# A change to a kernel

A Trainium2 kernel in raw Bass. Each change is traced through the code before it is run; then its result is given, and at the end why.

## The inputs

From the reference program:

~~~python
D_MODEL = 1024
BATCH = 1
SEQ = 512
DEPTH = 1
MIX_WIDTH = D_MODEL
MOBA_WIDTH = MIX_WIDTH // 2
MOBA_HEAD_DIM = 64
MOBA_HEADS = MOBA_WIDTH // MOBA_HEAD_DIM
MOBA_BLOCK = 256
MOBA_TOPK = 3
QUERY_CHUNK = 128
GDN_WIDTH = MIX_WIDTH - MOBA_WIDTH
GDN_HEAD_DIM = 128
GDN_HEADS = GDN_WIDTH // GDN_HEAD_DIM
GDN_CONV = 4
GDN_CHUNK = 64
IN_SPLITS = (MOBA_WIDTH,) * 4 + (GDN_WIDTH,) * 4 + (GDN_HEADS, GDN_HEADS)
IN_WIDTH = sum(IN_SPLITS)
RMS_EPS = 1e-6
NEG_INF = -1e30
CHUNK = 64
EPS = 1e-6
LRU_WIDTH = D_MODEL
LRU_HEADS = 8
LRU_HEAD_DIM = LRU_WIDTH // LRU_HEADS
LRU_CONV = 4
LRU_C = 8.0
CONV_WIDTH = D_MODEL
CONV_GROUPS = 8
CONV_K = 3
N_BRANCHES = 2
IN_COLS = 2 * LRU_WIDTH + 3 * CONV_WIDTH + N_BRANCHES * D_MODEL
PEER_HEADS = 8
PEER_NKEYS = 128
PEER_N = PEER_NKEYS * PEER_NKEYS
PEER_DKEY = 256
PEER_HALF = PEER_DKEY // 2
PEER_TOPK = 16
PEER_BLOCK = 128
_drawn_inputs = setup_inputs
def setup_inputs(seed=0):
    out = dict(first_inputs(seed))
    for name, value in second_inputs(seed + 1).items():
        if name != "x":
            out[name + "_2"] = value
    return out
def setup_inputs(seed=0):
    import zlib
    import numpy as np
    out = dict(_drawn_inputs(seed))
    spreads = {}
    factors = {'norm1_g_2': 2.831,
     'conv_a_b_2': 15.427,
     'b_a_2': 64.0,
     'b_x_2': 64.0,
     'norm2_g_2': 26.392,
     'final_g_2': 8.077}
    for name, (base, spread) in spreads.items():
        noise = np.random.default_rng([zlib.crc32(name.encode()), seed]).standard_normal(out[name].shape)
        drawn = base * np.exp(spread * noise) if base else spread * noise
        out[name] = __import__('jax').numpy.asarray(drawn.astype(out[name].dtype))
    for name, factor in factors.items():
        out[name] = (out[name] * factor).astype(out[name].dtype)
    return out
~~~

## The kernel

This version passes the check below. Parts that the changes do not touch are left out, as marked.

~~~python
from contextlib import ExitStack
import concourse.bass as bass
from concourse import mybir
F32 = mybir.dt.float32
F32R = mybir.dt.float32r
BF16 = mybir.dt.bfloat16
U32 = mybir.dt.uint32
ALU = mybir.AluOpType
ACT = mybir.ActivationFunctionType
AX_X = mybir.AxisListType.X
P = 128
T = 512
TT = T // P
D = 1024
DC = D // P
# ... lines 16 to 20 left out
PROJ = 32
Z_FROM = 24
G_HEADS = 4
G_CONV = 4
BA = 2 * G_HEADS
LEVELS = 7
SEC = 256
L_HEADS = 8
PEER_HEADS, NKEYS, TOPK = 8, 128, 16
EXPERT_TILES = NKEYS
# ... lines 31 to 35 left out
COLS, _at = {}, 0
for _name, _n in (("norm_pre", 8), ("norm1", 8), ("norm2", 8), ("conv", 48), ("conv_a", 32),
                  ("conv_a_b", 8), ("b_a", 8), ("b_x", 8), ("conv_b", 24), ("lam", 8)):
    COLS[_name] = (_at, _n)
    _at += _n
NCOLS = _at
COLS_A = COLS["conv_a"][0]
class Chain:
    def __init__(self, eng, sem, i=None, per=0, done=0):
        self.eng, self.sem, self.i, self.per, self.n, self.done = eng, sem, i, per, 0, done
    def value(self):
        return self.done + self.n if self.i is None else self.i * self.per + (self.done + self.n)
    def add(self, ins):
        self.n += 1
        ins.then_inc(self.sem, 1)
    def wait(self):
        self.eng.wait_ge(self.sem, self.value())
# ... lines 53 to 55 left out
    def end(self):
        assert self.i is None or self.n == self.per, (self.n, self.per)
def after(count):
    return count + 1
class Kit:
    def __init__(self, nc, ctx):
        self.nc, self.ctx, self.used = nc, ctx, []
    def sb(self, name, shape, dt=F32, ctx=None, side=None):
        return (ctx or self.ctx).enter_context(self.nc.sbuf_tensor(name, shape, dt, side=side))
    def sem(self, name):
        self.used.append(self.nc.alloc_semaphore(name=name))
        return self.used[-1]
    def credit(self):
# ... lines 69 to 75 stand in the diff
        self.used = []
    def sems(self, name, n):
        return [self.sem(f"{name}{i}") for i in range(n)]
def refined_rsqrt(chain, dve, out, root, square_sum, tmp, scale):
    chain(dve.tensor_scalar(square_sum, square_sum, scale, EPS, ALU.mult, ALU.add))
    chain(dve.reciprocal(out, root))
# ... lines 82 to 85 left out
class NormAndTurn:
    def __init__(self, nc, k, tag, out, weight, xs, stat, rooted=False):
        self.k, self.out, self.w0, self.xs, self.stat, self.rooted = k, out, COLS[weight][0], xs, stat, rooted
        self.vec, self.sq, self.root, self.scaled, self.turned, self.his, self.los = (
            k.sem(f"{tag}_{n}") for n in ("vec", "sq", "root", "scaled", "turned", "hi", "lo"))
    def squares(self, act, x_in=None):
        k, stat = self.k, self.stat
        for t in range(TT):
            if x_in is not None:
# ... lines 95 to 97 left out
        act.activation(stat[:, TT:2 * TT], stat[:, 0:TT], ACT.Sqrt, scale=1.0 / D, bias=k.eps[:, 0:1]).then_inc(self.root, 1)
    def highs(self, act):
        k = self.k
        for c in range(DC):
            act.wait_ge(self.turned, c + 1)
            act.activation(self.out[0][:, c, :], k.ps[c][:, :], ACT.Copy, scale=k.cols[:, self.w0 + c:self.w0 + c + 1]
                           ).then_inc(self.his, 1)
    def scale(self, dve):
# ... lines 106 to 113 left out
    def lows(self, dve):
        k = self.k
        hi, lo = self.out
        for c in range(DC):
            dve.wait_ge(self.his, c + 1)
            dve.scalar_tensor_tensor(out=lo[:, c, :], in0=k.ps[c][:, :], scalar=k.cols[:, self.w0 + c:self.w0 + c + 1],
                                     in1=hi[:, c, :].bitcast(F32), op0=ALU.mult, op1=ALU.subtract).then_inc(self.los, 1)
# ... lines 121 to 128 left out
    def low_ready(self, pe, c):
        pe.wait_ge(self.los, c + 1)
def project_first(nc, k, io, src, w8, proj, gates, z_raw):
    hi, lo = src
    beta, g = gates
    w_dram = io["w_in"][0].rearrange("(c p) n -> p c n", p=P)
    w0, n_ch = COLS["conv"][0], 3 * G_HEADS
    per, sections = SEC // P, 2
    step = per * sections
    steps = Z_FROM // step
    pairs, unit_pairs = n_ch // 2, G_HEADS
    with ExitStack() as st:
        raw = [k.sb(f"p_raw{b}", [P, DC, SEC], ctx=st) for b in range(sections)]
        whi = [k.sb(f"p_whi{b}", [P, DC, SEC], F32R, ctx=st) for b in range(sections)]
        wlo = [k.sb(f"p_wlo{b}", [P, DC, SEC], F32R, ctx=st) for b in range(sections)]
        w8h, w8l = (k.sb(f"p_w8{n}", [P, DC, BA], F32R, ctx=st) for n in "hl")
        ba_t = k.sb("p_ba_t", [BA, T], ctx=st)
        ba = k.sb("p_ba", [P, TT, BA], ctx=st)
        bias = k.sb("p_bias", [P, 2, G_HEADS], ctx=st)
        z = k.sb("p_z", [P, 3, TT, G_HEADS], ctx=st)
        acc, sq, root = ([k.sb(f"p_{n}{b}", [P, T], ctx=st) for b in range(2)] for n in ("acc", "sq", "root"))
        raw_in, w_hi, w_lo = (k.sems(f"p_{n}", sections) for n in ("raw_in", "w_hi", "w_lo"))
        product, kept = k.sems("p_product", step), k.sems("p_kept", step)
        acc_done, silu_done, squared, summed, rooted, unit = (
            k.sems(f"p_{n}", 2) for n in ("acc_done", "silu_done", "squared", "summed", "rooted", "unit"))
        vec, w8_split, w8_product, ba_kept, bias_in, z_made, z_act, decay_rate, gates_done, masks = (
            k.sem(f"p_{n}") for n in ("vec", "w8_split", "w8_product", "ba_kept", "bias_in", "z_made", "z_act",
                                      "decay_rate", "gates_done", "masks"))
        chunk = lambda i: (i * step + DQ0) % DZ0
        def steps_of(eng, body):
            body(0, False, False, False)
            body(1, True, True, False)
            with eng.Fori(2, steps - 1) as i:
# ... lines 162 to 165 left out
        rows = [k.sb(f"rows{n}", [P, P], ctx=st) for n in range(2)]
        n_first = COLS_A
# ... lines 168 to 175 stand in the diff
            @block.sync
            def _(sp):
                def load(i, b):
                    sp.dma_start(raw[b][:, :, :], w_dram[:, :, bass.ds(chunk(i) * P + b * SEC, SEC)]).then_inc(raw_in[b], 16)
                for t in range(TT):
# ... lines 181 to 186 stand in the diff
                    for b in range(sections):
                        sp.wait_ge(w_lo[b], after(i))
                        load(i, b)
                for b in range(2):
                    sp.dma_start(z_raw[b][:, :, :], w_dram[:, :, (Z0 + b) * P:(Z0 + b + 1) * P]).then_inc(z_in[b], 16)
            @block.gpsimd
            def _(pool):
                pool.memset(k.ident[:, :], 0.0).then_inc(ident_zero, 1)
# ... lines 195 to 200 stand in the diff
                order(pool.memset(k.upto[:, :], 1.0))
                order(pool.affine_select(out=k.upto[:, :], in_=k.upto[:, :], compare_op=ALU.is_ge, fill=0.0,
# ... lines 203 to 212 left out
                        order(pool.affine_select(out=m, in_=m, compare_op=ALU.is_ge, fill=0.0, base=base,
                                                 pattern=[[steps[0], n], [steps[1], 2 * half]], channel_multiplier=cm))
# ... lines 215 to 233 stand in the diff
                        mm = pe.transpose(k.ps[5][:, t * BA:(t + 1) * BA], ba_t[:, t * P:(t + 1) * P], k.ident[0:BA, 0:BA])
# ... lines 235 to 240 stand in the diff
                        pe.wait_ge(kept[n], after(i))
                        for c in range(DC):
                            for w, x in ((whi, hi), (whi, lo), (wlo, hi)):
# ... lines 244 to 250 stand in the diff
                                pe.wait_ge(ba_kept, after(2))
                                pe.wait_ge(squared[h], after(i - 1))
# ... lines 253 to 255 left out
            @block.scalar
            def _(act):
# ... lines 258 to 293 stand in the diff
                        act.activation(proj[:, i * 2 + (DQ0 + h - 2), :], acc[h][:, :], ACT.Silu).then_inc(silu_done[h], 1)
                def body(i, convolved, square, scaled):
                    for n in range(step):
                        act.wait_ge(product[n], after(i + 1))
# ... lines 298 to 306 stand in the diff
                                act.wait_ge(summed[h], after(i - 1))
                                act.wait_ge(unit[h], after(i * 2 - 4))
                                act.activation(root[h][:, :], k.ps[4 + h][:, :], ACT.Sqrt, bias=k.eps[:, 0:1]).then_inc(rooted[h], 1)
# ... lines 310 to 318 left out
            def _(dve):
                dve.memset(k.eps[:, :], EPS).then_inc(values_set, 1)
                dve.memset(k.ones[:, :], 1.0).then_inc(values_set, 1)
                for n, scale in ((0, P ** -0.5), (1, 1.0)):
                    dve.memset(k.qk_scale[:, 2 * n:2 * n + 2], scale).then_inc(values_set, 1)
                dve.wait_ge(values_set, 4)
                dve.wait_ge(rows_turned, 2)
                dve.tensor_copy(k.cols[:, 0:n_first], k.ps[6][:, 0:n_first]).then_inc(cols_done, 1)
                dve.tensor_copy(k.cols[:, n_first:NCOLS], k.ps[7][:, 0:n_rest]).then_inc(cols_done, 1)
                def low(i, b):
                    dve.wait_ge(w_hi[b], after(i + 1))
                    dve.tensor_tensor(wlo[b][:, :, :], raw[b][:, :, :], whi[b][:, :, :].bitcast(F32),
                                      ALU.subtract).then_inc(w_lo[b], 1)
# ... lines 332 to 347 left out
                def body(i, convolved, square, scaled):
                    low(i, 1)
                    if convolved:
                        for n in range(step):
# ... lines 352 to 359 stand in the diff
                            dve.wait_ge(rooted[h], after(i - 1))
                            y = proj[:, i * 2 + (DQ0 + h - 4), :]
# ... lines 362 to 364 left out
                                                     op0=ALU.mult, op1=ALU.mult).then_inc(unit[h], 1)
                dve.wait_ge(cols_done, 2)
# ... lines 367 to 379 stand in the diff
                        dve.wait_ge(bias_in, after(32))
                    dve.tensor_tensor(z[:, 0, t, :], ba[:, t, G_HEADS:BA], bias[:, 1, :], ALU.add).then_inc(z_made, 1)
                order = Chain(dve, gates_done, done=1)
                dve.wait_ge(decay_rate, after(1))
                dve.wait_ge(z_act, after(3))
                order(dve.tensor_scalar(z[:, 0, :, :], z[:, 0, :, :], 0.0, None, ALU.max))
                order(dve.tensor_tensor(z[:, 0, :, :], z[:, 0, :, :], z[:, 2, :, :], ALU.add))
                for t in range(TT):
                    order(dve.scalar_tensor_tensor(out=g[:, t, :], in0=z[:, 0, t, :], scalar=-1.0, in1=bias[:, 0, :],
                                                   op0=ALU.mult, op1=ALU.mult))
                low(1, 0)
                body(1, True, True, False)
                with dve.Fori(2, steps - 1) as i:
                    body(i, True, True, True)
                body(steps - 1, True, True, True)
def attention(nc, k, io, xt, raw, proj, mixed):
    hi, lo = xt
    w_dram = io["w_in"][0].rearrange("(c p) n -> p c n", p=P)
# ... lines 398 to 400 left out
    with ExitStack() as st:
        whi, wlo = ([k.sb(f"a_{n}{b}", [P, DC, P], F32R, ctx=st) for b in range(2)] for n in ("whi", "wlo"))
        raw_in, w_hi, w_lo = (k.sems(f"a_{n}", 2) for n in ("raw_in", "w_hi", "w_lo"))
        z_product, z_kept = k.sem("a_z_product"), k.sem("a_z_kept")
# ... lines 405 to 413 left out
        steps = [(p, b, qt) for p in range(2) for qt in range(TT) for b in range(2)]
# ... lines 415 to 418 left out
        dist_made, v_turned, v_kept, slopes_made = (k.sem(f"a_{n}") for n in ("dist_made", "v_turned", "v_kept", "slopes_made"))
        pair_ready, scored, logits_made, max_neg, exped, turned, kept_t, weighted, normed, vec = (
            k.sem(f"a_{n}") for n in ("pair_ready", "scored", "logits_made", "max_neg", "exped", "turned", "kept_t",
                                      "weighted", "normed", "vec"))
        k.credit()
        with nc.Block() as block:
            @block.sync
            def _(sp):
                for j, c in enumerate(z_chunks):
                    if j < 2:
                        continue
                    sp.wait_ge(w_lo[j % 2], after(j // 2))
                    sp.dma_start(raw[j % 2][:, :, :], w_dram[:, :, c * P:(c + 1) * P]).then_inc(raw_in[j % 2], 16)
# ... lines 432 to 439 left out
            def _(pe):
# ... lines 441 to 468 left out
                def project(i, n, part):
# ... lines 470 to 476 left out
                    at = (r - 1) * 8 + part * 4
# ... lines 478 to 496 left out
            def _(dve):
# ... lines 498 to 512 left out
                def low(j):
                    dve.wait_ge(w_hi[j % 2], after(j // 2 + 1))
                    dve.tensor_tensor(wlo[j % 2][:, :, :], raw[j % 2][:, :, :], whi[j % 2][:, :, :].bitcast(F32), ALU.subtract
                                      ).then_inc(w_lo[j % 2], 1)
# ... lines 517 to 542 left out
            def _(act):
# ... lines 544 to 548 left out
                def high(j):
                    if j >= 2:
                        act.wait_ge(raw_in[j % 2], after(j // 2 * 16))
                        act.wait_ge(z_product, after(j - 1))
                    act.activation(whi[j % 2][:, :, :], raw[j % 2][:, :, :], ACT.Copy).then_inc(w_hi[j % 2], 1)
# ... lines 554 to 573 left out
def delta_prepare(nc, k, qkv, gates, kept):
    beta, g = gates
    H = G_HEADS
    heads = lambda ap: ap.rearrange("p (h n) -> p h n", h=H)
    with ExitStack() as st:
        two = lambda name: [k.sb(f"d_{name}{a}", [P, H, P], ctx=st) for a in range(2)]
        qst, kst, vst, dec, at, m, mt, x, tmp = (two(n) for n in ("q", "k", "v", "dec", "at", "m", "mt", "x", "tmp"))
# ... lines 581 to 589 left out
        with nc.Block() as block:
# ... lines 591 to 656 left out
            def _(act):
                with act.Fori(0, TT // 2) as i:
# ... lines 659 to 667 left out
                    for a in range(2):
# ... lines 669 to 672 left out
                        for h in range(H):
                            act.activation(kept["kdec"][:, c, h, :], b3[:, h, :], ACT.Copy,
                                           scale=small[a][:, 3, h:h + 1]).then_inc(s["k_kept"][a], 1)
# ... lines 676 to 741 left out
def delta_scan(nc, k, gates, kept, qkv, o):
    beta, _ = gates
    H = G_HEADS
    heads = lambda ap: ap.rearrange("p (h n) -> p h n", h=H)
    with ExitStack() as st:
        S = k.sb("s_S", [P, H, P], ctx=st)
        z, vn = (k.sb(f"s_{n}", [P, H, P], ctx=st) for n in ("z", "vn"))
        neg = k.sb("s_neg", [P, TT, H], ctx=st)
        ks, qs, tz, intra, upd, z_done, vn_done, o_kept, o_done, s_done, neg_done = (
            k.sem(f"s_{n}") for n in ("ks", "qs", "tz", "intra", "upd", "z_done", "vn_done", "o_kept", "o_done", "s_done", "neg_done"))
        b = [heads(k.ps[n][:, :]) for n in range(5)]
        with nc.Block() as block:
            @block.tensor
            def _(pe):
                for c in range(TT):
                    tok = slice(c * P, (c + 1) * P)
# ... lines 758 to 782 left out
            def _(dve):
# ... lines 784 to 787 left out
                for c in range(TT):
# ... lines 789 to 797 left out
                    for h in range(H):
                        dve.tensor_scalar(vn[:, h, :], b[2][:, h, :], beta[:, c, h:h + 1], None, ALU.mult).then_inc(vn_done, 1)
# ... lines 800 to 813 left out
            def _(act):
                for c in range(TT):
                    act.wait_ge(intra, c + 1)
                    act.activation(o[:, c, :], k.ps[3][:, :], ACT.Copy).then_inc(o_kept, 1)
def gate_and_turn(nc, k, io, mixed, proj, out, raw):
    hi, lo = out
    H, half = G_HEADS, A_HEADS * A_DH
    with ExitStack() as st:
        sq = k.sb("m_sq", [P, TT, H, P], ctx=st)
        stat = k.sb("m_stat", [P, 4, TT * H], ctx=st)
        norm_w = k.sb("m_norm_w", [P, 1], ctx=st)
        m32 = k.sb("m_m32", [P, 2, T], ctx=st)
        names = ("w_in", "raw_in", "sq_done", "summed", "rooted", "vec", "scaled", "gated", "turned", "m32_done", "hi_done", "lo_done")
        s = {n: k.sem(f"m_{n}") for n in names}
        with nc.Block() as block:
            @block.sync
            def _(sp):
                sp.dma_start(norm_w[:, :], io["gdn_norm_w"].rearrange("a p -> p a")).then_inc(s["w_in"], 16)
                for c in range(2):
                    sp.dma_start(raw[c][:, :], io["w_out"][0, c * P:(c + 1) * P, :]).then_inc(s["raw_in"], 16)
                sp.wait_ge(s["raw_in"], 32)
            @block.scalar
            def _(act):
# ... lines 837 to 840 left out
                act.activation(stat[:, 1, :], stat[:, 0, :], ACT.Sqrt, scale=1.0 / P, bias=k.eps[:, 0:1]).then_inc(s["rooted"], 1)
# ... lines 842 to 844 left out
                for c in range(DC):
                    act.wait_ge(s["m32_done"], c + 1)
                    act.activation(hi[:, c, :], m32[:, c % 2, :], ACT.Copy).then_inc(s["hi_done"], 1)
            @block.vector
            def _(dve):
# ... lines 850 to 870 left out
                for c in range(DC):
                    gate(c + 1)
                    dve.wait_ge(s["hi_done"], c + 1)
                    dve.tensor_tensor(lo[:, c, :], m32[:, c % 2, :], hi[:, c, :].bitcast(F32), ALU.subtract).then_inc(s["lo_done"], 1)
# ... lines 875 to 882 left out
def project_out(nc, k, tag, weight, src, raw, stat_next, post=None, next_loads=()):
    hi, lo = src
    with ExitStack() as st:
        whi, wlo = ([k.sb(f"{tag}_{n}{b}", [P, D], F32R, ctx=st) for b in range(2)] for n in ("whi", "wlo"))
        raw_in, w_hi, w_lo = k.sems(f"{tag}_raw_in", 2), k.sems(f"{tag}_w_hi", 2), k.sems(f"{tag}_w_lo", 2)
        used, summed, next_in, total_squared, total = (
            k.sem(f"{tag}_{n}") for n in ("used", "summed", "next_in", "total_squared", "total"))
        squares = k.sb(f"{tag}_squares", [P, 2, D], ctx=st)
        if post is not None:
            stat = k.sb(f"{tag}_stat", [P, 5, TT], ctx=st)
            halves = k.sb(f"{tag}_halves", [P, TT, 2], ctx=st)
            post_w = k.sb(f"{tag}_post_w", [P, D], ctx=st)
            junk = k.sb(f"{tag}_junk", [P, 2, T], ctx=st)
            normed = k.sb(f"{tag}_normed", [P, 2, T], ctx=st)
            post_in, sq_done, sums_done, rooted, vec, normed_done = (
                k.sem(f"{tag}_{n}") for n in ("post_in", "sq_done", "sums_done", "rooted", "vec", "normed_done"))
        with nc.Block() as block:
            @block.sync
            def _(sp):
                if post is not None:
                    sp.dma_start(post_w[:, :], post.partition_broadcast(P)).then_inc(post_in, 16)
                for c in range(2, DC):
                    sp.wait_ge(w_lo[c % 2], c // 2)
                    sp.dma_start(raw[c % 2][:, :], weight[c * P:(c + 1) * P, :]).then_inc(raw_in[c % 2], 16)
# ... lines 907 to 911 left out
            def _(dve):
                for c in range(DC):
                    b = c % 2
                    if c >= 2:
                        dve.wait_ge(raw_in[b], 16 * (c // 2))
                        dve.wait_ge(used, c - 1)
                    dve.tensor_copy(whi[b][:, :], raw[b][:, :]).then_inc(w_hi[b], 1)
                    dve.wait_ge(w_hi[b], c // 2 + 1)
                    dve.tensor_tensor(wlo[b][:, :], raw[b][:, :], whi[b][:, :].bitcast(F32), ALU.subtract).then_inc(w_lo[b], 1)
                if post is None:
# ... lines 922 to 941 left out
            def _(pe):
                for c in range(DC):
                    b = c % 2
                    pe.wait_ge(w_lo[b], c // 2 + 1)
                    for n in range(2 * TT):
                        t, f = n // 2, slice(n % 2 * T, n % 2 * T + T)
                        for x, w in ((hi, whi), (hi, wlo), (lo, whi)):
                            mm = pe.matmul(k.ps[n][:, :], x[:, c, t * P:(t + 1) * P], w[b][:, f],
                                           start=(c == 0 and x is hi and w is whi), stop=(c == DC - 1 and x is lo))
                        if c == DC - 1:
                            mm.then_inc(summed, 1)
                    if c < DC - 1:
                        mm.then_inc(used, 1)
            @block.scalar
            def _(act):
                if post is not None:
# ... lines 958 to 964 left out
                    act.activation(stat[:, 1, :], stat[:, 0, :], ACT.Sqrt, scale=1.0 / D, bias=k.eps[:, 0:1]).then_inc(rooted, 1)
# ... lines 966 to 976 left out
def mixers(nc, k, io, src, out, raw, out_raw):
    hi, lo = src
    mhi, mlo = out
    w_dram = io["w_in_2"][0].rearrange("(c p) n -> p c n", p=P)
    last = L_HEADS - 1
    with ExitStack() as st:
        whi, wlo = ([k.sb(f"x_{n}{s}", [P, DC, P], F32R, ctx=st) for s in range(7)] for n in ("whi", "wlo"))
# ... lines 984 to 987 left out
        raw_in, w_hi, w_lo, product = (k.sems(f"x_{n}", 7) for n in ("raw_in", "w_hi", "w_lo", "product"))
# ... lines 989 to 996 left out
        norm = NormAndTurn(nc, k, "x_norm", src, "norm1",
# ... lines 998 to 1054 left out
                    chain(dve.tensor_scalar(xc[:, :], p[:, :], col("conv_a", i, 3), col("conv_a_b", i), ALU.mult, ALU.add))
                    for j in (2, 1, 0):
                        d = 3 - j
                        ins = dve.scalar_tensor_tensor(out=xc[:, d:T], in0=p[:, 0:T - d], scalar=col("conv_a", i, j),
                                                       in1=xc[:, d:T], op0=ALU.mult, op1=ALU.add)
# ... lines 1060 to 1067 left out
                    chain(dve.tensor_scalar(yb[:, :], cv[:, :], col("conv_b", i, 2), None, ALU.mult))
                    for j in (1, 0):
                        d = 2 - j
                        chain(dve.scalar_tensor_tensor(out=yb[:, d:T], in0=cv[:, 0:T - d], scalar=col("conv_b", i, j),
                                                       in1=yb[:, d:T], op0=ALU.mult, op1=ALU.add))
# ... lines 1073 to 1167 left out
def choose_experts(nc, k, io, src, chosen, rows, residual, acts):
    H, K, LOW = PEER_HEADS, TOPK, -3.0e38
    hi, lo = src
    keys = io["peer_subkeys_2"][0].rearrange("h s n c -> n (h s) c")
    w_dram = io["peer_wq_2"][0].rearrange("(c p) n -> p c n", p=P)
    steps = 4
# ... lines 1174 to 1178 left out
    with ExitStack() as st:
        raw = [k.sb(f"k_raw{b}", [P, DC, SEC], ctx=st) for b in range(2)]
        whi = [k.sb(f"k_whi{b}", [P, DC, SEC], F32R, ctx=st) for b in range(4)]
        wlo = [k.sb(f"k_wlo{b}", [P, DC, SEC], F32R, ctx=st) for b in range(4)]
# ... lines 1183 to 1209 left out
        raw_in, w_hi, w_lo = k.sems("k_raw_in", 2), k.sems("k_w_hi", 4), k.sems("k_w_lo", 4)
        product, q_kept, scored = k.sems("k_product", per), k.sems("k_q_kept", per), k.sems("k_scored", per)
# ... lines 1212 to 1218 left out
        def low(eng, sec):
            b = sec % 4
            eng.wait_ge(w_hi[b], after(sec // 4 + 1))
            eng.tensor_tensor(wlo[b][:, :, :], raw[sec % 2][:, :, :], whi[b][:, :, :].bitcast(F32), ALU.subtract
                              ).then_inc(w_lo[b], 1)
        gain = k.sb("k_gain", [P, D], ctx=st)
        gain_in, row_made, rows_done = k.sem("k_gain_in"), k.sem("k_row_made"), k.sem("k_rows_done")
        k.credit()
        xs = [a[:, 8 * n:8 * n + 8, :].rearrange("p g n -> p (g n)") for a in (sc[0], rest) for n in range(2)]
        norm = NormAndTurn(nc, k, "k_norm", src, "norm2", xs, k.norm_stat, rooted=True)
        with nc.Block() as block:
# ... lines 1230 to 1326 left out
            def _(act):
                def high(sec):
                    b = sec % 4
                    act.wait_ge(raw_in[sec % 2], after(16 * (sec // 2 + 1)))
                    if sec >= 4:
                        act.wait_ge(product[2 * (sec % 2) + 1], after(sec // 2 - 1))
                    act.activation(whi[b][:, :, :], raw[sec % 2][:, :, :], ACT.Copy).then_inc(w_hi[b], 1)
# ... lines 1334 to 1516 left out
PER = 4
TOK_TILE = 4
CHUNK = 64
# ... lines 1520 to 1522 left out
PIECES = 8
# ... lines 1524 to 1526 left out
def expert_products(nc, k, io, src, chosen, rows, acts, weights, spread, residual, out):
    hi, lo = src
# ... lines 1529 to 1532 left out
    steps = DENSE // TOK_TILE
# ... lines 1534 to 1536 left out
    with ExitStack() as st:
        raw = [k.xh[:, b, :] for b in range(2)]
# ... lines 1539 to 1552 left out
        def loop(eng, body, chunk=lambda c: None):
# ... lines 1554 to 1590 left out
        with nc.Block() as block:
            @block.sync
            def _(sp):
# ... lines 1594 to 1600 left out
                def load_weighting(n, u):
                    at = bass.ds(n * PER + u, 1)
# ... lines 1603 to 1636 left out
            def _(pool):
# ... lines 1638 to 1652 left out
                def store(c, piece):
                    at, slot = piece * (NKEYS // PIECES), c % 2 * CHUNK
# ... lines 1655 to 1749 left out
            def _(dve):
                def low(n, u):
                    b, before = place(n, u)
                    for f in range(2):
                        dve.wait_ge(s["hi_done"][b], after(before * 2 + (f + 1)))
                        dve.tensor_tensor(ulo[b][:, 4 * f:4 * f + 4, :], k.ps[2 * b + f][:, :].rearrange("p (c n) -> p c n", c=4),
                                          uhi[b][:, 4 * f:4 * f + 4, :].bitcast(F32), ALU.subtract).then_inc(s["lo_done"][b], 1)
# ... lines 1757 to 1802 left out
                def weigh_next(n, u):
                    to, at = (u + 1) % PER, (n * PER + (u + 1)) % EXPERT_TILES
# ... lines 1805 to 1861 left out
            def _(act):
                def high(n, u):
                    b, before = place(n, u)
                    act.wait_ge(s["product"][b], after(before))
                    for f in range(2):
                        act.wait_ge(s["turned"][b], after(before * 2 + (f + 1)))
                        act.activation(uhi[b][:, 4 * f:4 * f + 4, :], k.ps[2 * b + f][:, :].rearrange("p (c n) -> p c n", c=4),
                                       ACT.Copy).then_inc(s["hi_done"][b], 1)
# ... lines 1870 to 1920 left out
def build(nc, io, out):
    with ExitStack() as ctx:
        k = Kit(nc, ctx)
        k.ps = [ctx.enter_context(nc.psum_tensor(f"bank{b}", [P, T], F32)) for b in range(8)]
        k.ident = k.sb("ident", [P, P])
        k.cols = k.sb("cols", [P, NCOLS])
        k.eps = k.sb("eps", [P, 1])
# ... lines 1928 to 1932 left out
        with ExitStack() as st:
# ... lines 1934 to 1936 left out
            k.qk_scale = k.sb("qk_scale", [P, G_HEADS], ctx=st)
            w8 = k.sb("w8", [P, DC, BA], ctx=st)
            mixed = k.sb("mixed", [P, TT, D], ctx=st)
            proj = k.sb("proj", [P, PROJ, T], ctx=st)
            gates = (k.sb("beta", [P, TT, G_HEADS], ctx=st), k.sb("g", [P, TT, G_HEADS], ctx=st))
            with ExitStack() as st2:
                xt = (k.sb("xt_hi", [P, DC, T], F32R, ctx=st2), k.sb("xt_lo", [P, DC, T], F32R, ctx=st2))
                z_raw = [k.sb(f"z_raw{b}", [P, DC, P], ctx=st2) for b in range(2)]
                project_first(nc, k, io, xt, w8, proj, gates, z_raw)
# ... lines 1946 to 1949 left out
            with ExitStack() as st2:
                qkv = proj[:, DQ0:DZ0, :]
                kept = {n: proj[:, at:at + TT, :].rearrange("p c (h n) -> p c h n", h=G_HEADS)
                        for n, at in (("intra", Q0), ("inv", K0), ("kdec", V0))}
                kept["v"] = k.sb("kept_v", [P, TT, G_HEADS, P], ctx=st2)
                kept["rates"] = k.sb("kept_rates", [P, TT, 2, G_HEADS], ctx=st2)
# ... lines 1956 to 1981 left out
        with ExitStack() as st:
            chosen = k.sb("chosen", [P, 3, DENSE + TOK_TILE], ctx=st)
            rows = {"x": k.sb("row_x", [P, D], ctx=st), "index": k.sb("row_index", [P, P], U32, ctx=st),
                    "weight": k.sb("row_weight", [P, P], ctx=st)}
            xt = (k.sb("xt3_hi", [P, DC, T], F32R, ctx=st), k.sb("xt3_lo", [P, DC, T], F32R, ctx=st))
            choose_experts(nc, k, io, xt, chosen, rows, residual, acts)
            k.end_stage()
            spread = k.sb("u_spread", [P, NKEYS, P], ctx=st)
            rows["dot"] = k.sb("row_dot", [P, P], ctx=st)
            rows["slots"] = [k.sb(f"row_slot{n}", [P, D], ctx=st) for n in range(SLOTS)]
            expert_products(nc, k, io, xt, chosen, rows, acts, weights, spread, residual, out)
            k.end_stage()
_INS = ["x", "norm_pre_w", "w_in", "conv_w", "a_log", "dt_bias", "gdn_norm_w", "w_out", "norm_post_w", "norm1_g_2",
        "w_in_2", "conv_a_w_2", "conv_a_b_2", "w_a_2", "b_a_2", "w_x_2", "b_x_2", "lru_lambda_2", "conv_b_w_2",
        "w_out_2", "norm2_g_2", "peer_wq_2", "peer_subkeys_2", "peer_u_2", "peer_v_2", "final_g_2"]
def kernel(**inputs):
    import numpy as _np
    import concourse.bacc as _bacc
    from concourse.bass_utils import run_bass_kernel_spmd as _run
    nc = _bacc.Bacc("TRN2", target_bir_lowering=False, num_devices=1)
    arrays, io = {}, {}
    for name in _INS:
        a = _np.ascontiguousarray(inputs[name])
        arrays[f"in_{name}_dram"] = a
        io[name] = nc.dram_tensor(f"in_{name}_dram", a.shape, mybir.dt.from_np(a.dtype), kind="ExternalInput").ap()
# ... lines 2007 to 2010 left out
~~~

## The check

Each version is built for the chip and then run in the instruction-level simulator with its race detector on. The run must end, and the outputs must be finite and agree with the reference within bounds. A version can fail by a data race, a semaphore race, a deadlock, NaN or inf, wrong values, a read of memory that it has not written, or a refusal by the build. The simulator fills memory that was never written with NaN and refuses most reads of bytes that still belong to an earlier tile.

## Change 1, to the kernel above

~~~diff
--- before.py
+++ after.py
@@ -69,7 +69,6 @@
         engines = (self.nc.sync, self.nc.scalar, self.nc.vector, self.nc.tensor)
         for n, sem in enumerate(self.used):
             engines[n % len(engines)].sem_inc(sem, 1)
-        self.nc.all_engine_barrier()
     def end_stage(self):
         self.nc.clear_and_free_semaphores(self.used)
         self.nc.all_engine_barrier()
@@ -168,8 +167,19 @@
         n_rest = NCOLS - n_first
         k.credit()
         x_in = k.sems("x_in", TT)
-        rows_in, w8_in, ident_zero, ident_done, row_made, values_set, rows_turned, cols_done = (
-            k.sem(n) for n in ("rows_in", "w8_in", "ident_zero", "ident_done", "row_made", "values_set", "rows_turned", "cols_done"))
+        warm = k.sb("p_warm", [P, 1], ctx=st)
+        rows_in, other_rows_in, w8_in, ident_zero, ident_done, row_made, values_set, rows_turned, cols_done = (
+            k.sem(n) for n in ("rows_in", "other_rows_in", "w8_in", "ident_zero", "ident_done", "row_made", "values_set", "rows_turned", "cols_done"))
+        vectors = (("norm_pre", io["norm_pre_w"]), ("norm1", io["norm1_g_2"]), ("norm2", io["norm2_g_2"]),
+                   ("conv", io["conv_w"].rearrange("a k c -> a (k c)")),
+                   ("conv_a", io["conv_a_w_2"].rearrange("a k c -> a (k c)")),
+                   ("conv_a_b", io["conv_a_b_2"]), ("b_a", io["b_a_2"]), ("b_x", io["b_x_2"]),
+                   ("conv_b", io["conv_b_w_2"].rearrange("a k c -> a (k c)")), ("lam", io["lru_lambda_2"]))
+        def load_rows(eng, some, arrived):
+            for name, rows_of in some:
+                r0, n = COLS[name]
+                tile, r0 = (rows[0], r0) if r0 < n_first else (rows[1], r0 - n_first)
+                eng.dma_start(tile[r0:r0 + n, :], rows_of.rearrange("a (c p) -> (a c) p", p=P)).then_inc(arrived, 16)
         late = proj[:, Q0:Q0 + DC, :].rearrange("p (t a) n -> p t (a n)", t=TT)
         norm = NormAndTurn(nc, k, "p_norm", src, "norm_pre", [late[:, t, :] for t in range(TT)], stat)
         with nc.Block() as block:
@@ -181,6 +191,7 @@
                     sp.dma_start(k.xh[:, t, :], io["x"][0, t * P:(t + 1) * P, :]).then_inc(x_in[t], 16)
                 for b in range(sections):
                     load(0, b)
+                sp.dma_start(w8[:, :, :], w_dram[:, :, PROJ * P:PROJ * P + BA]).then_inc(w8_in, 16)
                 for n, name in enumerate(("a_log", "dt_bias")):
                     sp.dma_start(bias[:, n, :], io[name][0].partition_broadcast(P)).then_inc(bias_in, 16)
                 with sp.Fori(1, steps) as i:
@@ -195,6 +206,7 @@
                 pool.wait_ge(ident_zero, 1)
                 pool.affine_select(out=k.ident[:, :], in_=k.ident[:, :], compare_op=ALU.not_equal, fill=1.0,
                                    base=0, pattern=[[-1, P]], channel_multiplier=1).then_inc(ident_done, 1)
+                load_rows(pool, vectors[4:], other_rows_in)
                 pool.iota(k.row[:, :], [[1, NKEYS]], base=0, channel_multiplier=0,
                           allow_small_or_imprecise_dtypes=True).then_inc(row_made, 1)
                 order = Chain(pool, masks, done=1)
@@ -215,19 +227,30 @@
             @block.tensor
             def _(pe):
                 pe.wait_ge(ident_done, 1)
-                pe.wait_ge(rows_in, 160)
+                pe.wait_ge(rows_in, 16 * 4)
+                pe.wait_ge(other_rows_in, 16 * 6)
                 pe.transpose(k.ps[6][:, 0:n_first], rows[0][0:n_first, :], k.ident[0:n_first, 0:n_first]).then_inc(rows_turned, 1)
                 pe.transpose(k.ps[7][:, 0:n_rest], rows[1][0:n_rest, :], k.ident[0:n_rest, 0:n_rest]).then_inc(rows_turned, 1)
                 pe.wait_ge(cols_done, 2)
                 pe.wait_ge(values_set, 4)
                 norm.tensor(pe)
-                norm.low_ready(pe, DC - 1)
-                pe.wait_ge(w8_split, after(2))
-                for c in range(DC):
-                    for w, x in ((w8h, hi), (w8h, lo), (w8l, hi)):
-                        mm = pe.matmul(k.ps[4][0:BA, :], w[:, c, :], x[:, c, :], start=(c == 0 and w is w8h and x is hi),
-                                       stop=(c == DC - 1 and w is w8l))
-                mm.then_inc(w8_product, 1)
+                def first_product():
+                    pe.wait_ge(w_hi[0], after(1))
+                    for c in range(DC):
+                        norm.low_ready(pe, c)
+                        for x in (hi, lo):
+                            pe.matmul(k.ps[0][:, :], whi[0][:, c, 0:P], x[:, c, :], start=(c == 0 and x is hi), stop=False)
+                    pe.wait_ge(w_lo[0], after(1))
+                    for c in range(DC):
+                        mm = pe.matmul(k.ps[0][:, :], wlo[0][:, c, 0:P], hi[:, c, :], start=False, stop=(c == DC - 1))
+                    mm.then_inc(product[0], 1)
+                def gate_product():
+                    pe.wait_ge(w8_split, after(2))
+                    for c in range(DC):
+                        for w, x in ((w8h, hi), (w8h, lo), (w8l, hi)):
+                            mm = pe.matmul(k.ps[4][0:BA, :], w[:, c, :], x[:, c, :], start=(c == 0 and w is w8h and x is hi),
+                                           stop=(c == DC - 1 and w is w8l))
+                    mm.then_inc(w8_product, 1)
                 def turn_gates():
                     pe.wait_ge(ba_kept, after(1))
                     for t in range(TT):
@@ -235,6 +258,9 @@
                     mm.then_inc(w8_product, 1)
                 def body(i, convolved, square, scaled):
                     for n in range(step):
+                        if isinstance(i, int) and i == n == 0:
+                            first_product()
+                            continue
                         b, j = n // per, n % per
                         if j == 0:
                             pe.wait_ge(w_lo[b], after(i + 1))
@@ -244,7 +270,9 @@
                                 mm = pe.matmul(k.ps[n][:, :], w[b][:, c, j * P:(j + 1) * P], x[:, c, :],
                                                start=(c == 0 and w is whi and x is hi), stop=(c == DC - 1 and w is wlo))
                         mm.then_inc(product[n], 1)
-                        if n == 0 and isinstance(i, int) and i == 0:
+                        if n == 1 and isinstance(i, int) and i == 0:
+                            gate_product()
+                        if n == 2 and isinstance(i, int) and i == 0:
                             turn_gates()
                         if n == 0 and scaled:
                             for h in range(2):
@@ -258,36 +286,30 @@
                 def high(i, b):
                     act.wait_ge(raw_in[b], after(i * 16 + 16))
                     act.activation(whi[b][:, :, :], raw[b][:, :, :], ACT.Copy).then_inc(w_hi[b], 1)
-                for name, rows_of in (("norm_pre", io["norm_pre_w"]), ("norm1", io["norm1_g_2"]), ("norm2", io["norm2_g_2"]),
-                                      ("conv", io["conv_w"].rearrange("a k c -> a (k c)")),
-                                      ("conv_a", io["conv_a_w_2"].rearrange("a k c -> a (k c)")),
-                                      ("conv_a_b", io["conv_a_b_2"]), ("b_a", io["b_a_2"]), ("b_x", io["b_x_2"]),
-                                      ("conv_b", io["conv_b_w_2"].rearrange("a k c -> a (k c)")), ("lam", io["lru_lambda_2"])):
-                    r0, n = COLS[name]
-                    tile, r0 = (rows[0], r0) if r0 < n_first else (rows[1], r0 - n_first)
-                    act.dma_start(tile[r0:r0 + n, :], rows_of.rearrange("a (c p) -> (a c) p", p=P)).then_inc(rows_in, 16)
-                act.dma_start(w8[:, :, :], w_dram[:, :, PROJ * P:PROJ * P + BA]).then_inc(w8_in, 16)
+                load_rows(act, vectors[:4], rows_in)
                 act.wait_ge(values_set, 1)
+                act.activation(warm[:, :], k.eps[:, :], ACT.Sqrt)
                 norm.squares(act, x_in)
-                high(0, 0)
                 act.wait_ge(cols_done, 2)
                 norm.highs(act)
                 high(0, 1)
-                act.wait_ge(w8_product, after(1))
-                act.activation(ba_t[:, :], k.ps[4][0:BA, :], ACT.Copy).then_inc(ba_kept, 1)
-                act.wait_ge(w8_product, after(2))
-                act.activation(ba[:, :, :], k.ps[5][:, 0:TT * BA].rearrange("p (t n) -> p t n", t=TT), ACT.Copy
-                               ).then_inc(ba_kept, 1)
-                act.wait_ge(ba_kept, after(2))
-                act.activation(beta[:, :, :], ba[:, :, 0:G_HEADS], ACT.Sigmoid)
-                act.wait_ge(z_made, after(TT))
-                act.activation(z[:, 1, :, :], z[:, 0, :, :], ACT.Abs).then_inc(z_act, 1)
-                act.wait_ge(z_act, after(1))
-                act.activation(z[:, 1, :, :], z[:, 1, :, :], ACT.Exp, scale=-1.0).then_inc(z_act, 1)
-                act.wait_ge(z_act, after(2))
-                act.activation(z[:, 2, :, :], z[:, 1, :, :], ACT.Ln, bias=1.0).then_inc(z_act, 1)
-                act.wait_ge(bias_in, after(32))
-                act.activation(bias[:, 0, :], bias[:, 0, :], ACT.Exp).then_inc(decay_rate, 1)
+                def gate_inputs():
+                    act.wait_ge(w8_product, after(1))
+                    act.activation(ba_t[:, :], k.ps[4][0:BA, :], ACT.Copy).then_inc(ba_kept, 1)
+                def gate_rates():
+                    act.wait_ge(w8_product, after(2))
+                    act.activation(ba[:, :, :], k.ps[5][:, 0:TT * BA].rearrange("p (t n) -> p t n", t=TT), ACT.Copy
+                                   ).then_inc(ba_kept, 1)
+                    act.wait_ge(ba_kept, after(2))
+                    act.activation(beta[:, :, :], ba[:, :, 0:G_HEADS], ACT.Sigmoid)
+                    act.wait_ge(z_made, after(TT))
+                    act.activation(z[:, 1, :, :], z[:, 0, :, :], ACT.Abs).then_inc(z_act, 1)
+                    act.wait_ge(z_act, after(1))
+                    act.activation(z[:, 1, :, :], z[:, 1, :, :], ACT.Exp, scale=-1.0).then_inc(z_act, 1)
+                    act.wait_ge(z_act, after(2))
+                    act.activation(z[:, 2, :, :], z[:, 1, :, :], ACT.Ln, bias=1.0).then_inc(z_act, 1)
+                    act.wait_ge(bias_in, after(32))
+                    act.activation(bias[:, 0, :], bias[:, 0, :], ACT.Exp).then_inc(decay_rate, 1)
                 def silu(i):
                     for h in range(2):
                         act.wait_ge(acc_done[h], after(i))
@@ -298,9 +320,17 @@
                         act.activation(proj[:, chunk(i) + n, :], k.ps[n][:, :], ACT.Copy).then_inc(kept[n], 1)
                         if n % per == per - 1 and not (isinstance(i, int) and i == steps - 1):
                             high(i + 1, n // per)
-                        if n == 2 and convolved:
-                            if isinstance(i, int) and i == 1:
+                        if isinstance(i, int) and i == 0:
+                            if n == 1:
+                                gate_inputs()
+                            if n == 2:
+                                gate_rates()
+                        if isinstance(i, int) and i == 1:
+                            if n == 1:
                                 silu(1)
+                            if n == 3:
+                                silu(2)
+                        elif n == 2 and convolved:
                             silu(i + 1)
                         if n == 1 and scaled:
                             for h in range(2):
@@ -352,8 +382,9 @@
                             dve.wait_ge(kept[n], after(i))
                         if isinstance(i, int) and i == 1:
                             convolve(1)
+                            low(i + 1, 0)
                         convolve(i + 1)
-                    if not (isinstance(i, int) and i == steps - 1):
+                    if not (isinstance(i, int) and i in (1, steps - 1)):
                         low(i + 1, 0)
                     if scaled:
                         for h in range(2):
@@ -367,13 +398,16 @@
                 for t in range(TT):
                     dve.wait_ge(x_in[t], 16)
                 norm.scale(dve)
+                dve.wait_ge(raw_in[0], after(16))
+                dve.tensor_copy(whi[0][:, :, :], raw[0][:, :, :]).then_inc(w_hi[0], 1)
+                norm.lows(dve)
+                low(0, 0)
                 dve.wait_ge(w8_in, 16)
                 dve.tensor_copy(w8h[:, :, :], w8[:, :, :]).then_inc(w8_split, 1)
                 dve.wait_ge(w8_split, after(1))
                 dve.tensor_tensor(w8l[:, :, :], w8[:, :, :], w8h[:, :, :].bitcast(F32), ALU.subtract).then_inc(w8_split, 1)
-                low(0, 0)
-                norm.lows(dve)
                 low(0, 1)
+                low(1, 0)
                 for t in range(TT):
                     if t == 0:
                         dve.wait_ge(ba_kept, after(2))
~~~

### Trace

1. Hunks in order.
- `Kit.credit`: the `all_engine_barrier()` after the +1 increments goes.
- New `warm` [P,1], new semaphore `other_rows_in`, list `vectors`, helper `load_rows`.
- sync: the `w8` DMA moves here.
- pool: `load_rows(pool, vectors[4:], other_rows_in)`.
- tensor: waits 64 and 96 replace 160; `first_product` (bank 0), `gate_product` (bank 4), `turn_gates` (bank 5) are placed after n=0, 1, 2 of step 0.
- scalar: four row loads, a warming Sqrt, no `high(0, 0)`; `gate_inputs`, `gate_rates` in step 0; `silu(1)` and `silu(2)` at n=1 and n=3 of step 1.
- vector `body`: for i=1, `low(2, 0)` comes between `convolve(1)` and `convolve(2)`.
- vector start: `whi[0]` is copied here, `norm.lows` precedes `low(0, 0)`, and a `low(1, 0)` is added after `low(0, 1)`.

2. Rows. `n_first` = 8+8+8+48 = 72, `n_rest` = 32+8+8+8+24+8 = 88. `vectors[:4]` fills rows[0], 4 DMAs, 64 counts; `vectors[4:]` fills rows[1], 6 DMAs, 96 counts. Both PE waits need every increment. The DMAs do not cast, so either kind of queue is legal. Closed by `pe.wait_ge(other_rows_in, 16 * 6)`.

3. Is `warm` legal? It reads `k.eps`, and `act.wait_ge(values_set, 1)` can only be met by the first memset, that of eps. Nothing reads `warm`. No fault; the size added is one float per partition.

4. Does `first_product` overwrite a turned bank early? It writes bank 0 after `norm.low_ready(pe, 0)`, thus los >= 1. `lows` for c=0 waited `his` >= 1 and read bank 0, so both readers are finished. Later c wait for their own hi and lo chunks. `start` is true only at c=0 with hi. The wlo products follow `w_lo[0]` >= 2. All 24 products are there, and `whi[0]` was written by the vector engine before w_hi[0] reached 2. This place is sound.

5. Step 0 for a cycle. PE n=1 uses section 0 and needs only kept[1] >= 1 (the credit). `gate_product` waits w8_split >= 3; vector makes it after `low(0, 0)`, with no need of PE. Act n=1 waits product[1] >= 2, copies, runs `high(1, 0)` with raw_in[0] >= 33 (load(1,0), allowed by w_lo[0] >= 2), then `gate_inputs`. PE n=2 waits w_lo[1] >= 2, from `low(0, 1)`, which needs `high(0, 1)` only. `turn_gates` waits ba_kept >= 2, from `gate_inputs`. Act n=2 `gate_rates` waits w8_product >= 3. Vector's gate part waits ba_kept >= 3. No cycle appears.

6. The added `low(1, 0)`: `dve.wait_ge(w_hi[0], after(2))`, value 3: credit, vector's copy, act's `high(1, 0)`. Act issued that after product[0] and product[1] were met, so PE is done with wlo[0] of step 0. It writes wlo[0] and takes w_lo[0] to 1 + 2 = 3. By itself it is ordered.

7. Was the former call to `low(1, 0)` moved or copied? The printed kernel, after the gate chain, has
`low(1, 0)`
`body(1, True, True, False)`
and the last hunk ends at `if t == 0: dve.wait_ge(ba_kept, after(2))`. No hunk removes the later line. The new version therefore calls `low(1, 0)` twice: before the gates and after `order(...)` for g.

8. Run with numbers. `steps` = 24 // 4 = 6, so sync runs i = 1..5. After the first `low(1, 0)`, w_lo[0] = 3.
- sync, i=2: `sp.wait_ge(w_lo[0], after(2))` is 3, met. (Its i=1 b=1 wait is met by `low(0, 1)`.) It starts a DMA of chunk 2 into raw[0].
- PE, i=1, n=0: `pe.wait_ge(w_lo[0], after(1 + 1))` is 3, met; `kept[0]` >= 2 is met by act's first copy. It reads wlo[0] and whi[0].
- vector, after the gates: the second `low(1, 0)` waits w_hi[0] >= 3, already met, reads raw[0] and whi[0], and writes wlo[0].

Is there an edge between the second call and those two? The vector's waits before it are ba_kept, bias_in, gates_done, decay_rate and z_act, all signs of step 0 work. None follows load(2,0) or PE's step 1 products. The other two wait for w_lo[0] = 3, which the first call supplies. So the DMA write of raw[0] is unordered with the vector read, and the vector write of wlo[0] is unordered with PE's reads.

9. Would timing or equal values hide it? PE's reads of wlo[0] get equal bytes only if raw[0] still holds chunk 1; a race detector looks at order, not value. If the DMA lands first, wlo[0] becomes chunk 2 minus the high part of chunk 1, which is wrong as well.

10. Further effect. The second call raises w_lo[0] to 4. Then `sp.wait_ge(w_lo[0], after(3))`, and PE's wait for step 2, are met before `low(2, 0)` has run: every later handover of section 0 is one ahead. Act's `high(2, 0)` may rewrite whi[0] beside the second call's read too. Surplus counts let waits pass, so no hang follows from it.

11. Other reordering: in `body(1)`, `low(2, 0)` waits w_hi[0] >= 4, made by act at n=1 of step 1 before `silu(1)`; `convolve(1)` stands ahead of it and its own inner waits are partly left out. `silu(2)` at n=3 waits acc_done after `high(2, 0)` and `silu(1)` are issued at n=1, so the vector can proceed. No fault is found in the printed lines.

12. The removed barrier. Each credit is +1, and waits are `after(count)`. A late credit can only make a wait stricter: real increments alone must exceed count. Data safety holds. But z_product in attention, `act.wait_ge(z_product, after(j - 1))` with j=2, value 2, is meant to be met by credit plus one; whether two PE increments could meet it instead, which would be a semaphore race, turns on left-out lines. How strictly the detector treats it is not settled by the lines, and it lies in a later stage. In the first stage, the lockstep handovers and exact totals need the credit.

13. Weighing. The doubled `low(1, 0)` leaves raw[0] and wlo[0] with unordered accesses on every schedule, in step 1 of the first stage. Its surplus count and the credit change are semaphore matters that come beside or after it. The forecast is a data race, first on raw[0] or wlo[0]; a semaphore race is the second candidate, wrong values the third.

Verdict before the run: it fails with a data race (chance of passing: 4 in 100).

### Result

The version failed with a data race.

~~~text
RaceCondition: Single-core race (core 0)
READ(p_raw0) without proper synchronization with prior op WRITE(p_raw0) that updates p_raw_in0 to 49, but this READ only waited on p_raw_in0 >= 33. The prior op is SDMA packets on HWDGE queue of SP (qSPDynamicHW) engines 0,1,2,3,4,5,6,7,8,9,10,11,12,13,14,15 (#11 on engine 0).
Prior Instruction I-117 :  SP DMACopy out=[dt.float32@p_raw0_set:[[2048, 128], [256, 8], [1, 256]], R64[SP_bcreg0_lo:SP_bcreg0_hi]] in=[dt.float32@in_w_in_dram_set:R[SP_tmp_115][[4104, 128], [525312, 8], [1, 256]], R64[SP_bcreg0_lo:SP_bcreg0_hi]] queue=qSPDynamicHW mode=Copy oob_is_err=True cce_op=AluOpType.bypass single_packet=False ant_dge_precooked=True  update:S[p_raw_in0]+=16
Current Instruction I-1033 : DVE TensorTensor wait:S[p_w_hi0]>=3 out=[dt.float32r@p_wlo0_set:[[2048, 128], [1, 2048]]] in=[dt.float32@p_raw0_set:[[2048, 128], [1, 2048]], dt.float32@p_whi0_set:[[2048, 128], [1, 2048]]] op=AluOpType.subtract  update:S[p_w_lo0]++1
~~~

## Trying a fix

Steps 7 and 8 found it. The late `low(1, 0)` is I-1033: it waits for p_w_hi0 >= 3, hence p_raw_in0 >= 33, while the step 2 load raises p_raw_in0 to 49. The early call stays; the late one goes.

~~~diff
--- before.py
+++ after.py
@@ -422,5 +422,4 @@
                     order(dve.scalar_tensor_tensor(out=g[:, t, :], in0=z[:, 0, t, :], scalar=-1.0, in1=bias[:, 0, :],
                                                    op0=ALU.mult, op1=ALU.mult))
-                low(1, 0)
                 body(1, True, True, False)
                 with dve.Fori(2, steps - 1) as i:
~~~

One subtraction per section and step restores the count: `w_lo[0]` reaches 3 once, after the only read of chunk 1, and the load of chunk 2 follows that read. PE's step 1 still gets its value from the early call. The remaining risk is the barrier taken out of `Kit.credit`: credits on other engines may be unordered with increments in later stages. Left-out lines around `convolve` and the moved `silu` calls add a smaller doubt. Chance of passing: 77 in 100.

The patched version failed with a semaphore race.

~~~text
SemaphoreRace: DVE (I-1922) waits for semaphore $109 a_v_turned >= 2, which can be met by Activation (I-1291) (incremented it to 1), PE (I-1331) (incremented it to 2) and also by PE (I-1331) (incremented it to 2), PE (I-1335) (incremented it to 3), PE (I-1339) (incremented it to 4), PE (I-1343) (incremented it to 5): on hardware the wait may pass after either.
~~~

### A second try, on top of the first

The run shows that the first fault is gone and that it hid a second, the one step 12 suspected on another semaphore. In attention, a_v_turned is credited by Activation (I-1291) and then raised by PE (I-1331, I-1335, I-1339, I-1343). DVE's I-1922 waits for 2. The credit plus I-1331 meets it; so do I-1331 and I-1335 if the credit is late. I-1335 is then ordered after neither the wait nor the credit. The change set this off by taking `self.nc.all_engine_barrier()` out of `Kit.credit`, which `attention` calls just before its Block. A repair has to order every credit before any engine's later increments. Reordering one credit would cure one semaphore only; `project_first` and `choose_experts` use the same helper, so the barrier belongs there again.

~~~diff
--- before.py
+++ after.py
@@ -70,4 +70,5 @@
         for n, sem in enumerate(self.used):
             engines[n % len(engines)].sem_inc(sem, 1)
+        self.nc.all_engine_barrier()
     def end_stage(self):
         self.nc.clear_and_free_semaphores(self.used)
~~~

With the barrier after the credits, each credited semaphore stands at 1 before any real increment, so the wait for 2 always counts the credit and I-1331, and later PE increments follow both. All three calls of `k.credit()` regain this order, and every engine meets the barrier at one place, so no deadlock is expected. The rest of change 1 stays. What remains is a fault that this message hid in a later stage or in left-out lines. Chance of passing: 90 in 100.

The patched version passed the check.

The run confirms both edits together, though not on a chip. They cure the data race and the semaphore race. Restoring the barrier takes back that line of the change, and with it any overlap across the credits; the rest stays, no hunk proven alone. The first forecast's "the only read of chunk 1" is false: `high(1, 0)` reads `raw[0]` too, also before the load. "All three calls" counts only printed ones. The second try's "A repair has to order every credit before any engine's later increments" is too strict: for `a_v_turned` it would also do to order I-1335 and the increments behind it after the wait. The wait and the increments of `a_v_turned` stand in left-out lines; the message alone shows them.

## Why change 1 failed

The deciding rule comes from the code: the increment of `w_lo[0]` releases `raw[0]`, so a later read of that chunk races with the refill unless something else orders it before the refill. Before the change, the one `low(1, 0)` stood after the gate section, so that release followed the last read.

A chip is exposed too: no wait or drain orders the late read of `raw[0]` before the refill, the load can land during the gate chain, `wlo[0]` can become a mixed difference while PE reads it, and the surplus increment puts later handovers one ahead (not run).

The second fault has its own rule. An increment that a wait for at least a count did not count is safe when it is ordered after the wait, or after the increments that the wait counted. The barrier in `Kit.credit` used to put every credit ahead of all later increments. Without it the set that the wait on `a_v_turned` counts is not fixed. By the counts alone, a late credit makes such a wait pass later and never sooner, as step 12 says of data.

The trace in hindsight. Steps 7 and 8 decided the first fault, and the counts there recompute. Step 1 is wrong on one place: `first_product` does not come after the n=0 product of step 0 but stands in its place, as the `continue` shows; the verdict does not turn on it. The run settles that the `raw[0]` pair is reported first; the `wlo[0]` pair and the surplus count in step 10 were not reported. Step 12's doubt about the removed barrier is settled as far as the kind of fault goes: once the data race was gone, the detector refused a late credit in attention, on `a_v_turned`. The `z_product` pair that step 12 names was not reported. Step 11 rested partly on left-out waits of `convolve`; the patched version passed with that order in place.

To carry over. When a change hoists a call that both reads a buffer and increments the semaphore that hands it back, check that the old call is gone, or that its read is still ordered before the refill and its increment is allowed for, and count that semaphore against the refill's wait. When it drops a barrier after initial increments, check for each wait that every increment it does not count is still ordered after the wait, or after the increments that it counts.
